# PEER gate softmax and key-index casts shared between the Vector and Scalar engines

A Trainium2 kernel in raw Bass, reviewed for correctness before it was run.

## The reference

~~~python
import math
import jax, jax.numpy as jnp
from jax import lax
import numpy as np
D_MODEL = 2048
BATCH = 1
SEQ = 256
DEPTH = 1
D_MIX = D_MODEL
D_CONV = D_MIX // 2
D_ATT = D_MIX - D_CONV
HEAD_DIM = 64
N_HEADS = D_ATT // HEAD_DIM
CONV_WIDTH = 31
IDX_HEADS = 16
IDX_DIM = 64
TOPK_MAX = 256
Q_BLOCK = 128
REL_BUCKETS = 32
REL_MAX_DIST = 128
PEER_HEADS = 8
PEER_KEYS = 128
PEER_N = PEER_KEYS * PEER_KEYS
PEER_DKEY = 256
PEER_TOPK = 16
PEER_BLOCK = 128
LN_EPS = 1e-5
ALPHA = (2.0 * DEPTH) ** 0.25
BETA = (8.0 * DEPTH) ** -0.25
COL_GLU = 2 * D_CONV
COL_Q = D_ATT
COL_K = D_ATT
COL_V = D_ATT
COL_QIDX = IDX_HEADS * IDX_DIM
COL_KIDX = IDX_DIM
COL_WIDX = IDX_HEADS
D_IN = COL_GLU + COL_Q + COL_K + COL_V + COL_QIDX + COL_KIDX + COL_WIDX
SPLITS = (COL_GLU,
          COL_GLU + COL_Q,
          COL_GLU + COL_Q + COL_K,
          COL_GLU + COL_Q + COL_K + COL_V,
          COL_GLU + COL_Q + COL_K + COL_V + COL_QIDX,
          COL_GLU + COL_Q + COL_K + COL_V + COL_QIDX + COL_KIDX)
kernel_name = "hymba_conformer_dsa_peer_deepnorm"
def layer_norm(x, g, b):
    xf = x.astype(jnp.float32)
    mu = jnp.mean(xf, axis=-1, keepdims=True)
    var = jnp.mean(jnp.square(xf - mu), axis=-1, keepdims=True)
    return ((xf - mu) * lax.rsqrt(var + LN_EPS) * g.astype(jnp.float32)
            + b.astype(jnp.float32)).astype(x.dtype)
def rel_bucket(dist):
    max_exact = REL_BUCKETS // 2
    d = jnp.maximum(dist, 0)
    large = max_exact + (jnp.log(jnp.maximum(d, 1).astype(jnp.float32) / max_exact)
                         / math.log(REL_MAX_DIST / max_exact)
                         * (REL_BUCKETS - max_exact)).astype(jnp.int32)
    large = jnp.minimum(large, REL_BUCKETS - 1)
    return jnp.where(d < max_exact, d, large)
def conv_group(a, dw_w, dw_b, cn_g, cn_b):
    h = a[..., :D_CONV] * jax.nn.sigmoid(a[..., D_CONV:])
    h = lax.conv_general_dilated(
        h, dw_w[:, None, :].astype(h.dtype), window_strides=(1,),
        padding=[(CONV_WIDTH - 1, 0)],
        dimension_numbers=('NWC', 'WIO', 'NWC'),
        feature_group_count=D_CONV) + dw_b
    h = layer_norm(h, cn_g, cn_b)
    return jax.nn.silu(h)
def dsa_attention(q, k, v, q_idx, k_idx, w_idx, rel_bias):
    B, S = q.shape[0], q.shape[1]
    n_sel = min(TOPK_MAX, S // 4)
    n_blocks = S // Q_BLOCK
    key_pos = jnp.arange(S, dtype=jnp.int32)
    scale = HEAD_DIM ** -0.5
    def block(i):
        t0 = i * Q_BLOCK
        qb = lax.dynamic_slice_in_dim(q, t0, Q_BLOCK, axis=1)
        qib = lax.dynamic_slice_in_dim(q_idx, t0, Q_BLOCK, axis=1)
        wb = lax.dynamic_slice_in_dim(w_idx, t0, Q_BLOCK, axis=1)
        q_pos = t0 + jnp.arange(Q_BLOCK, dtype=jnp.int32)
        causal = key_pos[None, :] <= q_pos[:, None]
        rel = jax.nn.relu(jnp.einsum('bthd,bsd->bths', qib, k_idx))
        score = jnp.einsum('bths,bth->bts', rel, wb).astype(jnp.float32)
        score = jnp.where(causal[None], score, -jnp.inf)
        _, sel = lax.top_k(score, n_sel)
        kg = jax.vmap(lambda kk, ii: kk[ii])(k, sel)
        vg = jax.vmap(lambda vv, ii: vv[ii])(v, sel)
        logits = jnp.einsum('bthd,btkhd->bhtk', qb, kg).astype(jnp.float32) * scale
        dist = q_pos[None, :, None] - sel
        bias = rel_bias.astype(jnp.float32)[rel_bucket(dist)]
        logits = logits + jnp.transpose(bias, (0, 3, 1, 2))
        logits = jnp.where((dist >= 0)[:, None], logits, -jnp.inf)
        p = jax.nn.softmax(logits, axis=-1).astype(v.dtype)
        return jnp.einsum('bhtk,btkhd->bthd', p, vg)
    out = lax.map(block, jnp.arange(n_blocks, dtype=jnp.int32))
    return jnp.transpose(out, (1, 0, 2, 3, 4)).reshape(B, S, N_HEADS * HEAD_DIM)
def peer(x, w_q, sub_keys, u_tab, v_tab):
    B, S, D = x.shape
    n_tok = B * S
    xt = x.reshape(n_tok, D)
    q = (xt @ w_q).reshape(n_tok, PEER_HEADS, 2, PEER_DKEY // 2)
    s = jnp.einsum('nhcd,hckd->nhck', q, sub_keys).astype(jnp.float32)
    s1, i1 = lax.top_k(s[:, :, 0], PEER_TOPK)
    s2, i2 = lax.top_k(s[:, :, 1], PEER_TOPK)
    cand_s = (s1[..., :, None] + s2[..., None, :]).reshape(n_tok, PEER_HEADS, PEER_TOPK * PEER_TOPK)
    cand_i = (i1[..., :, None] * PEER_KEYS + i2[..., None, :]).reshape(n_tok, PEER_HEADS, PEER_TOPK * PEER_TOPK)
    top_s, pos = lax.top_k(cand_s, PEER_TOPK)
    experts = jnp.take_along_axis(cand_i, pos, axis=-1)
    gates = jax.nn.softmax(top_s, axis=-1).astype(x.dtype)
    n_blocks = n_tok // PEER_BLOCK
    def block(i):
        t0 = i * PEER_BLOCK
        xb = lax.dynamic_slice_in_dim(xt, t0, PEER_BLOCK, axis=0)
        eb = lax.dynamic_slice_in_dim(experts, t0, PEER_BLOCK, axis=0)
        gb = lax.dynamic_slice_in_dim(gates, t0, PEER_BLOCK, axis=0)
        ub = u_tab[eb]
        h = jax.nn.gelu(jnp.einsum('td,thed->the', xb, ub), approximate=False)
        vb = v_tab[eb]
        return jnp.einsum('the,thed->td', gb * h, vb)
    out = lax.map(block, jnp.arange(n_blocks, dtype=jnp.int32))
    return out.reshape(B, S, D)
def setup_inputs(seed: int = 0) -> dict:
    key = jax.random.key(seed)
    ks = jax.random.split(key, 24)
    f32 = jnp.float32
    sd = D_MODEL ** -0.5
    def nrm(k, shape, s):
        return jax.random.normal(k, shape, f32) * s
    x = jax.random.normal(ks[0], (BATCH, SEQ, D_MODEL), f32)
    w_in = jnp.concatenate([
        nrm(ks[1], (DEPTH, D_MODEL, COL_GLU), sd),
        nrm(ks[2], (DEPTH, D_MODEL, COL_Q), sd),
        nrm(ks[3], (DEPTH, D_MODEL, COL_K), sd),
        nrm(ks[4], (DEPTH, D_MODEL, COL_V), sd * BETA),
        nrm(ks[5], (DEPTH, D_MODEL, COL_QIDX), sd),
        nrm(ks[6], (DEPTH, D_MODEL, COL_KIDX), sd),
        nrm(ks[7], (DEPTH, D_MODEL, COL_WIDX), sd),
    ], axis=-1)
    w_out = nrm(ks[8], (DEPTH, D_MIX, D_MODEL), BETA * D_MIX ** -0.5)
    b_out = nrm(ks[9], (DEPTH, D_MODEL), 0.01)
    dw_w = nrm(ks[10], (DEPTH, CONV_WIDTH, D_CONV), CONV_WIDTH ** -0.5)
    dw_b = nrm(ks[11], (DEPTH, D_CONV), 0.01)
    conv_ln_g = 1.0 + nrm(ks[12], (DEPTH, D_CONV), 0.01)
    conv_ln_b = nrm(ks[13], (DEPTH, D_CONV), 0.01)
    rel_bias = nrm(ks[14], (REL_BUCKETS, N_HEADS), 0.5)
    ln1_g = 1.0 + nrm(ks[15], (DEPTH, D_MODEL), 0.01)
    ln1_b = nrm(ks[16], (DEPTH, D_MODEL), 0.01)
    peer_wq = nrm(ks[17], (DEPTH, D_MODEL, PEER_HEADS * PEER_DKEY), sd)
    peer_sub_keys = nrm(ks[18], (DEPTH, PEER_HEADS, 2, PEER_KEYS, PEER_DKEY // 2), (PEER_DKEY // 2) ** -0.5)
    peer_u = nrm(ks[19], (DEPTH, PEER_N, D_MODEL), sd)
    peer_v = nrm(ks[20], (DEPTH, PEER_N, D_MODEL), BETA)
    ln2_g = 1.0 + nrm(ks[21], (DEPTH, D_MODEL), 0.01)
    ln2_b = nrm(ks[22], (DEPTH, D_MODEL), 0.01)
    return {"x": x, "w_in": w_in, "w_out": w_out, "b_out": b_out,
            "dw_w": dw_w, "dw_b": dw_b, "conv_ln_g": conv_ln_g, "conv_ln_b": conv_ln_b,
            "rel_bias": rel_bias, "ln1_g": ln1_g, "ln1_b": ln1_b,
            "peer_wq": peer_wq, "peer_sub_keys": peer_sub_keys,
            "peer_u": peer_u, "peer_v": peer_v, "ln2_g": ln2_g, "ln2_b": ln2_b}
def reference(x, w_in, w_out, b_out, dw_w, dw_b, conv_ln_g, conv_ln_b, rel_bias,
              ln1_g, ln1_b, peer_wq, peer_sub_keys, peer_u, peer_v, ln2_g, ln2_b):
    B, S, _ = x.shape
    for l in range(DEPTH):
        proj = x @ w_in[l]
        a_glu, q, k, v, q_idx, k_idx, w_idx = jnp.split(proj, SPLITS, axis=-1)
        conv_out = conv_group(a_glu, dw_w[l], dw_b[l], conv_ln_g[l], conv_ln_b[l])
        att_out = dsa_attention(
            q.reshape(B, S, N_HEADS, HEAD_DIM),
            k.reshape(B, S, N_HEADS, HEAD_DIM),
            v.reshape(B, S, N_HEADS, HEAD_DIM),
            q_idx.reshape(B, S, IDX_HEADS, IDX_DIM), k_idx, w_idx, rel_bias)
        mix = jnp.concatenate([conv_out, att_out], axis=-1) @ w_out[l] + b_out[l]
        x = layer_norm(ALPHA * x + mix, ln1_g[l], ln1_b[l])
        y = peer(x, peer_wq[l], peer_sub_keys[l], peer_u[l], peer_v[l])
        x = layer_norm(ALPHA * x + y, ln2_g[l], ln2_b[l])
    return x
_drawn_inputs = setup_inputs
def setup_inputs(seed=0):
    import zlib
    import numpy as np
    out = dict(_drawn_inputs(seed))
    spreads = {}
    factors = {'dw_b': 3.054, 'conv_ln_g': 4.06, 'conv_ln_b': 4.456, 'ln2_g': 5.523, 'ln2_b': 5.651}
    for name, (base, spread) in spreads.items():
        noise = np.random.default_rng([zlib.crc32(name.encode()), seed]).standard_normal(out[name].shape)
        drawn = base * np.exp(spread * noise) if base else spread * noise
        out[name] = __import__('jax').numpy.asarray(drawn.astype(out[name].dtype))
    for name, factor in factors.items():
        out[name] = (out[name] * factor).astype(out[name].dtype)
    return out
~~~

## The kernel before

This version passed the check below.

Parts that the change does not touch are left out, as marked.

~~~python
from contextlib import ExitStack
import concourse.bass as bass
import numpy as np
from concourse import mybir
F32 = mybir.dt.float32
I32 = mybir.dt.int32
U32 = mybir.dt.uint32
F32R = mybir.dt.float32r
BF16 = mybir.dt.bfloat16
ALU = mybir.AluOpType
ACT = mybir.ActivationFunctionType
AX = mybir.AxisListType
P = 128
D = 2048
S = 256
TI = S // P
KC = D // P
DC = D // 2
CC = DC // P
TAPS = 31
HD = 64
NH = 16
NSEL = 64
BUCKETS = 32
MAX_DIST = 128
PH = 8
PK = 128
TOP = 16
SLOTS = PH * TOP
EPS = 1e-5
ALPHA = 2.0 ** 0.25
NEG = -1.0e30
FILL = -1.0e37
TAKEN = -3.0e38
UNIT = 2048
QUARTER = UNIT // 4
WARM = 6
RING = 4
U_IDX, U_GLU, U_V, U_QK, U_OUT, U_WQ = 0, 8, 24, 32, 48, 64
U_END = U_WQ + 16
KWCOL = HD + NH
SKEW = S + P - 1
APART = P // NH
PLACES = 6
ALL = TI * SLOTS
WIDER_AT = 42
PLACE = [s % PLACES if s < WIDER_AT else (s - WIDER_AT + PLACES) % (PLACES + 1) for s in range(ALL)]
USES = [PLACE[:s + 1].count(PLACE[s]) for s in range(ALL)]
BEFORE_IT = [max((r for r in range(s) if PLACE[r] == PLACE[s]), default=-1) for s in range(ALL)]
TAIL = 2
PE_BANKS = 3
TAIL_BANKS = 2
UNITS = 3
QUERY_PARTS = 3
PARTS = 4
LATER = 2 * (PH - 2)
DENSE = 16
SKIP = PK * PK
DENSE_SLOT = [LATER * QUERY_PARTS + 4 + 5 * m // 4 for m in range(DENSE * PARTS)]
IDS_AT = 121
CHUNK = 16
CHUNKS = S // CHUNK
GATES_AT = 125
CHUNK_SLOTS = 3
ROW2_AT = GATES_AT + CHUNKS * CHUNK_SLOTS + 2
VALUES_AT = ROW2_AT + 1
ALONE = 50
ROW_OF = ([(0, j) for j in range(ALONE)] + [((n + 1) % 2, n // 2 + (n % 2) * ALONE) for n in range(2 * (SLOTS - ALONE))]
          + [(1, j) for j in range(SLOTS - ALONE, SLOTS)])
JOIN_AT = VALUES_AT + DENSE * PARTS
OUT_AT = JOIN_AT + 1
RANKED = [(0, 0), (0, 1), (1, 0), (0, 2), (1, 1), (0, 3), (0, 4), (1, 2), (0, 5), (1, 3), (0, 6), (1, 4), (0, 7),
          (1, 5), (1, 6), (1, 7)]
BEFORE = [(0, 0), (0, 1)]
ORDER = BEFORE + [(0, 2), (1, 0), (1, 1), (0, 3)] + RANKED[6:]
BLOCK_OF = [i * PH + h for i, h in RANKED]
UNIT_ORDER = [4, 5, 6, 8, 10, 12, 14, 7, 9, 11, 13, 15]
COUNTED = 4
COUNT_AT = 24
CHOSEN_AT = COUNT_AT + 1
PACE = 8
OUT_FIRST = (2, 0, 1, 3)
ASKED = [(0, 0), (0, 1), (1, 1), (1, 0)]
TURNED = ((0, 2, 1, 3), (0, 1, 2, 3))
HALF = P // 2
SPLIT = VALUES_AT
SPLIT_USES = [sum(SPLIT <= r and PLACE[r] == PLACE[s] for r in range(s + 1)) for s in range(ALL)]
FIRST_SPLIT = [min((ROW_OF[s][1] for s in range(SPLIT, ALL - TAIL) if ROW_OF[s][0] == i)) for i in range(TI)]
SPLIT_COL = [0, SLOTS - FIRST_SPLIT[0]]
SPLITS = SLOTS - FIRST_SPLIT[0] + SLOTS - FIRST_SPLIT[1]
TURN_AT = 123
def layer(nc, xT, x_tok, w_stream, w_kw, w_sub, conv_p, cln, bucket1h, rel_bias,
          b_out, ln1_col, ln_rows, uv_tab, dense_u, out):
    with ExitStack() as ctx:
        def sb(name, shape, dt=F32):
            return ctx.enter_context(nc.sbuf_tensor(name, shape, dt))
        def sem(name):
            return ctx.enter_context(nc.semaphore(name))
        psum = ctx.enter_context(nc.psum_tensor("psum", [P, 8, 512], F32))
# ... lines 100 to 105 left out
        KB = 1024
# ... lines 107 to 240 left out
        turned_rows = nc.dram_tensor("turned_rows", (NH, P, S), F32, kind="Internal").ap()
# ... lines 242 to 270 left out
        sig_done, glu_done, conv_done = sem("sig_done"), sem("glu_done"), sem("conv_done")
        v_copied = sem("v_copied")
        mean_done, centred, squared, var_done, sd_done, normed, conv_out = (
            sem(n) for n in ("mean_done", "centred", "squared", "var_done", "sd_done", "normed", "conv_out"))
        qk_copied, logit_done, logit_read, max_done, exp_done = (
            sem(n) for n in ("qk_copied", "logit_done", "logit_read", "max_done", "exp_done"))
        p_turned, pt_copied, pv_done, att_done = sem("turned"), sem("pt_copied"), sem("pv_done"), sem("att_done")
        att_turned, att_copied, mix_read = sem("att_turned"), sem("att_copied"), sem("mix_read")
        mix_done = sem("mix_done")
        var1, sd1, shift1, xn_dve, xn_act, xn_turned, x1_done = (
            sem(n) for n in ("var1", "sd1", "shift1", "xn_dve", "xn_act", "xn_turned", "x1_done"))
        q_done, q_copied, q_turned, q_keys_copied, key_done, key_copied = (
            sem(n) for n in ("q_done", "q_copied", "q_turned", "q_keys_copied", "key_done", "key_copied"))
        gate_sub, gate_exp, picked = sem("gate_sub"), sem("gate_exp"), sem("picked")
        bank_done = sem("bank_done")
        dense_in, v_dense_in = ([sem(f"{n}{k}") for k in range(2)] for n in ("dense_in", "v_dense_in"))
        dense_done, dense_copied, ids_turned, ids_copied, iota_made = (
            sem(n) for n in ("dense_done", "dense_copied", "ids_turned", "ids_copied", "iota_made"))
        joined, first_picked, apart_done = sem("joined"), sem("first_picked"), sem("apart_done")
        turn_ready, weight_whole = sem("turn_ready"), sem("weight_whole")
        v_half_in = [row_out, bias_in, b_in, wq_first_in, row_in, sub_in, row1_in]
        v_half_from = [16, 16, 16, 16, 16, 16, 32]
        counted, summed, chosen = sem("counted"), sem("summed"), sem("chosen")
        chunk_ready, chunk_done, chunk_mixed, v_dense_done = (
            sem(n) for n in ("chunk_ready", "chunk_done", "chunk_mixed", "v_dense_done"))
        gates_done, weight_done, y_last_done = sem("gates_done"), sem("weight_done"), sem("y_last_done")
        row2_done, row2_copied = sem("row2_done"), sem("row2_copied")
        wq_in = [sem(f"wq_in{k}") for k in range(UNITS)]
        unit_done, unit_copied, unit_scored, unit_keyed = (
            sem(n) for n in ("unit_done", "unit_copied", "unit_scored", "unit_keyed"))
        u_in = [sem(f"u_in{k}") for k in range(PLACES + 1)]
        v_in = [sem(f"v_in{k}") for k in range(TAIL)]
        dots_done, gelu_done, diag_done, y_done = (sem(n) for n in ("dots_done", "gelu_done", "diag_done", "y_done"))
        var2, sd2, res_done = sem("var2"), sem("sd2"), sem("res_done")
        total_step, conv_summed, sq_step, sq_summed = (sem(n) for n in ("total_step", "conv_summed", "sq_step", "sq_summed"))
        passed = {e: sem(f"passed_{e}") for e in ("pe", "act", "dve", "pool")}
        block = ctx.enter_context(nc.Block())
# ... lines 308 to 358 left out
        def _(pool):
# ... lines 360 to 380 left out
            pool.wait_ge(x_split, 4)
            pool.dma_start(bias, turned_rows.rearrange("h p s -> p h s")).then_inc(bias_in, 16)
            cut(masked, mask, NEG)
            pool.wait_ge(conv_done, 2)
# ... lines 385 to 418 left out
            for s in range(ALL):
                k = PLACE[s]
                i, j = ROW_OF[s]
                if s == 0:
                    pool.wait_ge(first_picked, 1)
                elif s == 1:
                    pool.wait_ge(picked, 1)
# ... lines 426 to 455 left out
        def _(pe):
# ... lines 457 to 722 left out
            def join():
                pe.wait_ge(y_last_done, JOIN_AT)
                for i in range(TI):
                    pe.matmul(bank(i, 2), ident_turned[:, :], y_third[:, i, :], start=False, stop=True, skip_group_check=True)
                    pe.matmul(bank(i, 3), ident_turned[:, :], y_last[:, i, :], start=False, stop=True, skip_group_check=True).then_inc(joined, 1)
            def unit_part(u, part):
                k = u % UNITS
# ... lines 730 to 766 left out
            def ids_turn():
                pe.wait_ge(picked, TI * PH)
                pe.wait_ge(gates_done, TI * PH)
                pe.wait_ge(dense_copied, DENSE)
                for a, t in enumerate((key_of[0], key_of[1], gate)):
# ... lines 772 to 832 left out
        def _(act):
# ... lines 834 to 837 left out
            def upper(u, k):
                act.wait_ge(w_in[k], (u - k) * (16 // RING) + 16)
                if not isinstance(u, int) or u >= RING:
                    act.wait_ge(w_used, u - (RING - 1))
                    if not isinstance(u, int):
                        act.sem_inc(passed["act"], 1)
                act.activation(w_hi[k], w_raw[k], ACT.Copy).then_inc(hi_done, 1)
            for q in range(4):
                act.wait_ge(x_in[q], 16)
                act.activation(xh[:, 4 * q:4 * q + 4, :], x_raw[:, 4 * q:4 * q + 4, :], ACT.Copy).then_inc(x_hi_done, 1)
            for q in range(4):
                part = slice(q * QUARTER, (q + 1) * QUARTER)
                act.wait_ge(w_in[0] if q == 3 else quarter_in[q], 16)
                act.activation(w_hi[0][:, part], w_raw[0][:, part], ACT.Copy).then_inc(hi_done if q == 3 else first_hi, 1)
            act.wait_ge(kw_done, 1)
            act.activation(widxT[:, :], ps[6][HD:KWCOL, 0:S], ACT.Copy).then_inc(widxT_copied, 1)
            for half in range(2):
                act.activation(kidxT[half * HD:(half + 1) * HD, :], ps[6][0:HD, 0:S], ACT.Copy).then_inc(kw_copied, 1)
            upper(1, 1)
            act.dma_start(conv_sb[:, :], conv_p).then_inc(small_in, 16)
# ... lines 858 to 860 left out
            act.wait_ge(widx_turned, 1)
            act.activation(widx[:, :], ps[5][:, 0:TI * NH], ACT.Copy).then_inc(kw_copied, 1)
            def relu(u):
                b = u % 2
# ... lines 865 to 870 left out
            act.wait_ge(row_done, 1)
            act.activation(dist_row[:, :], ps[7][:, 0:SKEW], ACT.Copy).then_inc(row_copied, 1)
            for u in range(CC):
                upper(u + 2, (u + 2) % RING)
                act.wait_ge(w_used, U_IDX + u + 1)
                if u >= 2:
                    act.wait_ge(score_done, u - 1)
                act.activation(qidx[u % 2][:, :], ps[u % 2][:, 0:S], ACT.Copy).then_inc(qidx_copied, 1)
                if u % RING:
                    relu(u - 1)
# ... lines 881 to 889 left out
            for n in range(2):
# ... lines 891 to 893 left out
                for i in range(TI):
                    act.activation(v_sb[:, i, n * 512:(n + 1) * 512], ps[2 * n + i][:, :], ACT.Copy).then_inc(v_copied, 1)
            upper(U_QK + 2, 2)
            def q_copy(hp):
# ... lines 898 to 901 left out
                act.wait_ge(logit_done, hp)
                act.activation(qT[:, :], ps[0][:, 0:S], ACT.Copy, scale=HD ** -0.5).then_inc(qk_copied, 1)
            def k_copy(hp):
                act.wait_ge(w_used, U_QK + 2 * hp + 2)
                act.activation(kT[:, :], ps[1][:, 0:S], ACT.Copy).then_inc(qk_copied, 1)
            def exps(hp):
                act.wait_ge(max_done, hp + 1)
# ... lines 909 to 913 left out
            def pt_copy(hp):
                act.wait_ge(p_turned, hp + 1)
                act.wait_ge(pv_done, hp + 1)
                act.activation(pT[0][:, :], ps[4][:, 0:2 * P], ACT.Copy).then_inc(pt_copied, 1)
                act.activation(pT[1][:, :], ps[5][:, :], ACT.Copy).then_inc(pt_copied, 1)
            def att_copy(hp):
                act.wait_ge(att_turned, hp + 1)
                act.activation(cat_h[:, CC + hp, :], ps[7][:, S:2 * S], ACT.Copy).then_inc(att_copied, 1)
            for hp in range(CC):
                q_copy(hp)
# ... lines 924 to 926 left out
                if hp == CC - 1:
                    act.wait_ge(var_done, 1)
                    act.activation(rstd_c[:, :], ps[7][:, 0:S], ACT.Sqrt, bias=eps[:, :]).then_inc(sd_done, 1)
                    for c in range(CC):
                        act.wait_ge(normed, c + 1)
                        act.activation(convT[:, c, :], convT[:, c, :], ACT.Silu, scale=cln_sb[:, c:c + 1],
                                       bias=cln_sb[:, CC + c:CC + c + 1]).then_inc(conv_out, 1)
                k_copy(hp)
                if hp:
# ... lines 936 to 950 left out
            for q in range(4):
                part = slice(q * QUARTER, (q + 1) * QUARTER)
                act.activation(w_hi[RING - 1][:, part], w_raw[RING - 1][:, part], ACT.Copy).then_inc(last_hi, 1)
            def sd_1(i):
                act.wait_ge(var1, i + 1)
                act.activation(sd[:, i:i + 1], mv[:, i, 1:2], ACT.Sqrt, bias=eps[:, :]).then_inc(sd1, 1)
            def norm_1(i, pieces):
                act.wait_ge(shift1, i + 1)
                for n in pieces:
                    x_n = x1[:, i, n * 512:(n + 1) * 512]
                    act.activation(x_n, x_n, ACT.Identity, scale=rstd[:, i:i + 1], bias=nmr[:, i:i + 1]).then_inc(xn_act, 1)
            def x1T_copy(i, banks):
                for m in banks:
# ... lines 964 to 968 left out
            def q_copy_tok(n):
                act.wait_ge(q_done, n + 1)
                act.activation(q_tok[n % 2][:, :], ps[n % 2][:, 0:2 * P], ACT.Copy).then_inc(q_copied, 1)
            def q_copy_keys(n):
                act.wait_ge(q_turned, n + 1)
                act.activation(q_keys[n % 2][:, :], ps[2 + n % 2][:, 0:2 * P], ACT.Copy).then_inc(q_keys_copied, 1)
            def key_copy(n):
                i, h = ASKED[n]
                act.wait_ge(key_done, n + 1)
                act.activation(key_sc[:, i, 2 * h:2 * h + 2, :], ps[2 + n % 2][:, 2 * P:4 * P].rearrange("p (c k) -> p c k", c=2),
                               ACT.Copy).then_inc(key_copied, 1)
            sd_1(0)
            norm_1(0, (2, 3))
# ... lines 982 to 984 left out
            key_copy(0)
            sd_1(1)
            norm_1(1, (2, 3))
            q_copy_tok(1)
            x1T_copy(1, (2, 3))
            def unit_copy(u):
                act.wait_ge(unit_done, u + 1)
                if u:
                    act.wait_ge(unit_scored, u)
                act.activation(qc, ps[0][:, 0:S], ACT.Copy).then_inc(unit_copied, 1)
            def unit_keys(u):
                act.wait_ge(unit_scored, u + 1)
                act.activation(key_sc[:, :, UNIT_ORDER[u], :], ps[2][:, 0:TI * PK].rearrange("p (i k) -> p i k", i=TI),
                               ACT.Copy).then_inc(unit_keyed, 1)
            def gate_exps(r):
                i, h = RANKED[r]
                act.wait_ge(gate_sub, r + 1)
                g = gate[:, i, h * TOP:(h + 1) * TOP]
                act.activation(g, g, ACT.Exp).then_inc(gate_exp, 1)
            def gelu(s):
                i, j = ROW_OF[s]
                act.wait_ge(dots_done, s + 1)
                act.activation(dots[:, s:s + 1], dots[:, s:s + 1], ACT.Gelu).then_inc(gelu_done, 1)
                if j % TOP == 0:
                    act.wait_ge(gates_done, ORDER.index((i, j // TOP)) + 1)
                act.wait_ge(gelu_done, s + 1)
                whole = act.activation(weight[:, s:s + 1], dots[:, s:s + 1], ACT.Identity, scale=row_gate[:, i, j:j + 1])
                if split(s):
                    whole.then_inc(weight_whole, 1)
                    if s == SPLIT:
                        act.wait_ge(turn_ready, 1)
                    act.wait_ge(weight_whole, s - SPLIT + 1)
                    c = split_col(s)
                    act.activation(weight_turned[HALF:P, c:c + 1], weight[0:HALF, s:s + 1], ACT.Copy)
                    act.activation(weight_turned[0:HALF, c:c + 1], weight[HALF:P, s:s + 1], ACT.Copy).then_inc(weight_done, 1)
                else:
                    whole.then_inc(weight_done, 1)
# ... lines 1022 to 1029 left out
            def row2_copy(m):
                act.wait_ge(row2_done, m + 1)
                act.activation(rows2[:, m // 4, m % 4 * 512:(m % 4 + 1) * 512], spare[m % 2], ACT.Copy).then_inc(row2_copied, 1)
            def dense_copy(v):
                act.wait_ge(dense_done, v + 1)
                if v == 0:
                    act.wait_ge(unit_scored, LATER)
                act.wait_ge(picked, ORDER.index(RANKED[v]) + 1)
                act.activation(mixed[:, BLOCK_OF[v], :], spare[v % 2][:, 0:S], ACT.Gelu).then_inc(dense_copied, 1)
            def ids_copy():
# ... lines 1040 to 1043 left out
            def apart(c, part):
# ... lines 1045 to 1049 left out
                for t in range(CHUNK * part // CHUNK_SLOTS, CHUNK * (part + 1) // CHUNK_SLOTS):
                    u = c * CHUNK + t
                    last = act.activation(first_key[c % 2][:, t, :], iota_wide, ACT.Square, bias=slot_key[1][:, u:u + 1])
                if part == CHUNK_SLOTS - 1:
                    last.then_inc(apart_done, 1)
            def sd_rows(i):
                act.wait_ge(var2, i + 1)
                act.activation(sd[:, i:i + 1], mv[:, i, 1:2], ACT.Sqrt, bias=eps[:, :]).then_inc(sd2, 1)
            gate_exps(0)
            gelu(0)
            q_copy_tok(2)
            q_copy_keys(1)
            gelu(1)
            key_copy(1)
            q_copy_tok(3)
            q_copy_keys(2)
            gelu(2)
            q_copy_keys(3)
            key_copy(2)
            key_copy(3)
            act.sem_inc(unit_copied, 1)
            act.sem_inc(unit_keyed, 1)
            for s in range(3, ALL):
                gelu(s)
                if s % QUERY_PARTS == 0 and 1 <= s // QUERY_PARTS <= LATER:
                    unit_copy(s // QUERY_PARTS - 1)
                if s % QUERY_PARTS == 2 and 1 <= s // QUERY_PARTS <= LATER:
                    unit_keys(s // QUERY_PARTS - 1)
                r, t = s // PACE + 1, s % PACE
                if t == 7 and r < TI * PH:
                    gate_exps(r)
                if s - 1 in DENSE_SLOT and DENSE_SLOT.index(s - 1) % PARTS == PARTS - 1:
                    dense_copy(DENSE_SLOT.index(s - 1) // PARTS)
                if s == IDS_AT + 1:
                    ids_copy()
                c = s - GATES_AT + CHUNK_SLOTS
                if 0 <= c < CHUNKS * CHUNK_SLOTS:
                    apart(c // CHUNK_SLOTS, c % CHUNK_SLOTS)
                if ROW2_AT < s <= ROW2_AT + 4:
                    for m in range(2):
                        row2_copy(2 * (s - ROW2_AT - 1) + m)
                if s == OUT_AT + 2:
                    sd_rows(0)
            sd_rows(1)
        @block.vector
        def _(dve):
            steps = [0]
            def link(ins):
# ... lines 1098 to 1105 left out
            dve.memset(scratch[:, 0:S], 0.0).then_inc(warm_up, 1)
            dve.sem_inc(glu_done, 4)
            dve.sem_inc(att_done, 1)
            dve.sem_inc(pv_done, 1)
# ... lines 1110 to 1114 left out
            def lower(u):
                k = u % RING
                dve.wait_ge(hi_done, u + 1)
                dve.tensor_tensor(w_lo[k], w_raw[k], w_hi[k].bitcast(F32), ALU.subtract).then_inc(lo_dve, 1)
            def x_lower(q):
                dve.wait_ge(x_hi_done, q + 1)
                dve.tensor_tensor(xl[:, 4 * q:4 * q + 4, :], x_raw[:, 4 * q:4 * q + 4, :], xh[:, 4 * q:4 * q + 4, :].bitcast(F32),
                                  ALU.subtract).then_inc(x_split, 1)
            def first_lower(q):
                part = slice(q * QUARTER, (q + 1) * QUARTER)
                dve.wait_ge(*((hi_done, 1) if q == 3 else (first_hi, q + 1)))
                dve.tensor_tensor(w_lo[0][:, part], w_raw[0][:, part], w_hi[0][:, part].bitcast(F32),
                                  ALU.subtract).then_inc(lo_dve if q == 3 else first_lo, 1)
            x_lower(0)
            x_lower(1)
# ... lines 1130 to 1199 left out
            def softmax_in(hp):
# ... lines 1201 to 1210 left out
                link(last)
                dve.tensor_scalar(nm[:, :], mx[:, :], -1.0, None, ALU.mult).then_inc(max_done, 1)
            def heads_out(hp):
                dve.wait_ge(pv_done, hp + 2)
# ... lines 1215 to 1219 left out
            def att_lower(hp):
                dve.wait_ge(att_copied, hp + 1)
                dve.tensor_tensor(cat_l[:, CC + hp, :], ps[7][:, S:2 * S], cat_h[:, CC + hp, :].bitcast(F32),
                                  ALU.subtract).then_inc(att_lo, 1)
            for hp in range(CC):
                for j in range(2):
# ... lines 1226 to 1248 left out
            for half in range(2):
                part = slice(half * (CC // 2), (half + 1) * (CC // 2))
                dve.wait_ge(conv_out, (half + 1) * (CC // 2))
                link(dve.tensor_copy(cat_h[:, part, :], convT[:, part, :]))
                dve.tensor_tensor(cat_l[:, part, :], convT[:, part, :], cat_h[:, part, :].bitcast(F32), ALU.subtract).then_inc(cat_lo, 1)
            lower(U_OUT + 2)
            att_lower(CC - 2)
# ... lines 1256 to 1301 left out
            for q in range(4):
                part = slice(q * QUARTER, (q + 1) * QUARTER)
                dve.wait_ge(last_hi, q + 1)
                dve.tensor_tensor(w_lo[RING - 1][:, part], w_raw[RING - 1][:, part], w_hi[RING - 1][:, part].bitcast(F32),
                                  ALU.subtract).then_inc(last_lo, 1)
            def norm_1(i):
                for n in range(2):
                    x_n = x1[:, i, n * 512:(n + 1) * 512]
                    dve.tensor_scalar(x_n, x_n, mv[:, i, 0:1], rstd[:, i:i + 1], ALU.subtract, ALU.mult).then_inc(xn_dve, 1)
            def x1T_copy(i):
                for m in range(2):
# ... lines 1313 to 1350 left out
            def first_keys_top():
                dve.wait_ge(key_copied, 1)
                i, h = RANKED[0]
                src = [key_sc[:, i, 2 * h + c, :] for c in range(2)]
                for c in range(2):
                    last = dve.max(val[c][:, 0:8], src[c])
                link(last)
                for c in range(2):
                    last = dve.max_index(idx[c][:, 0:8], val[c][:, 0:8], src[c])
                link(last)
                for c in range(2):
                    last = dve.tensor_copy(idxf[c][:, 0:1], idx[c][:, 0:1])
                link(last)
                dve.scalar_tensor_tensor(out=eid[:, 0:1], in0=idxf[0][:, 0:1], scalar=float(PK), in1=idxf[1][:, 0:1],
                                         op0=ALU.mult, op1=ALU.add).then_inc(first_picked, 1)
                for c in range(2):
                    last = dve.match_replace(sw2[c], val[c][:, 0:8], src[c], TAKEN)
                link(last)
                for c in range(2):
                    last = dve.max(val[c][:, 8:16], sw2[c])
                link(last)
                for c in range(2):
                    last = dve.max_index(idx[c][:, 8:16], val[c][:, 8:16], sw2[c])
                link(last)
            def sums_top(r):
                i, h = RANKED[r]
                link(dve.tensor_tensor(cand[0].rearrange("p (a b) -> p a b", a=TOP), across(val[0][:, :]), down(val[1][:, :]), ALU.add))
                link(top16([(gate[:, i, h * TOP:(h + 1) * TOP], pos[:, :], cand[0], cand[1])]))
            def hits():
                dve.tensor_scalar(posp[0][:, :], pos[:, :], 4, None, ALU.logical_shift_right)
                dve.tensor_scalar(posp[1][:, :], pos[:, :], TOP - 1, None, ALU.bitwise_and)
                for c in range(2):
                    last = dve.tensor_copy(idxf[c][:, :], idx[c][:, :])
                link(last)
                for c in range(2):
                    last = dve.tensor_copy(posf[c][:, :], posp[c][:, :])
                link(last)
                for c in range(2):
                    last = dve.tensor_tensor(hit[c], across(posf[c][:, :]), iota_v, ALU.is_equal)
                link(last)
            def experts(r):
                i, h = RANKED[r]
                q = i * PH + h
                pick = [t[:, i, h * TOP:(h + 1) * TOP] for t in key_of]
                for c in range(2):
                    last = dve.tensor_tensor(hit[c], hit[c], down(idxf[c][:, :]), ALU.mult)
                link(last)
                for c in range(2):
                    last = dve.tensor_reduce(pick[c], hit[c], AX.X, ALU.add)
                link(last)
                if (i, h) in BEFORE:
                    j = 1 if r == 0 else 0
                    dve.scalar_tensor_tensor(out=eid[:, q * TOP + j:(q + 1) * TOP], in0=pick[0][:, j:], scalar=float(PK),
                                             in1=pick[1][:, j:], op0=ALU.mult, op1=ALU.add).then_inc(picked, 1)
            def mark(i, h):
                q = i * PH + h
                first, second = (t[:, i, h * TOP:(h + 1) * TOP] for t in key_of)
                dve.scalar_tensor_tensor(out=posf[0][:, :], in0=first, scalar=float(PK), in1=second, op0=ALU.mult, op1=ALU.add)
                link(dve.tensor_tensor(hit[0], across(first), down(dense_key[:, :]), ALU.is_equal))
                link(dve.tensor_reduce(of_dense[:, :], hit[0], AX.X, ALU.add))
                if q == TI * PH - 1:
                    link(dve.scalar_tensor_tensor(out=last_f[:, :], in0=of_dense[:, TOP - TAIL:TOP], scalar=float(SKIP),
                                                  in1=posf[0][:, TOP - TAIL:TOP], op0=ALU.mult, op1=ALU.add))
                    for a in range(2):
                        link(dve.tensor_scalar(last_id[:, a, :], last_f[:, :], 2.0, float(a), ALU.mult, ALU.add))
                dve.scalar_tensor_tensor(out=eid[:, q * TOP:(q + 1) * TOP], in0=of_dense[:, :], scalar=float(SKIP),
                                         in1=posf[0][:, :], op0=ALU.mult, op1=ALU.add).then_inc(picked, 1)
            def divide(i, h):
                g, r = (t[:, i, h * TOP:(h + 1) * TOP] for t in (gate, row_gate))
                link(dve.scalar_tensor_tensor(out=r, in0=of_dense[:, :], scalar=0.5, in1=g, op0=ALU.is_lt, op1=ALU.mult))
                dve.tensor_tensor(g, g, of_dense[:, :], ALU.mult).then_inc(gates_done, 1)
            def popularity(i, h):
                link(dve.max(best8[i][:, :], key_sc[:, i, 2 * h, :]))
                link(dve.scalar_tensor_tensor(out=popular[:, :], in0=key_sc[:, i, 2 * h, :], scalar=best8[i][:, COUNTED - 1:COUNTED],
                                              in1=popular[:, :], op0=ALU.is_ge, op1=ALU.add))
            def choose():
                dve.wait_ge(summed, 1)
                link(dve.scalar_tensor_tensor(out=popular[:, :], in0=iota_wide, scalar=-1.0 / PK, in1=ps[3][:, 0:PK],
                                              op0=ALU.mult, op1=ALU.add))
                link(top16([(dense_count[:, :], dense_key_i[:, :], popular[:, :], ones[:, :])]))
                dve.tensor_copy(dense_key[:, :], dense_key_i[:, :]).then_inc(chosen, 1)
                dve.wait_ge(chosen, 1)
            def gates_in(r):
                i, h = RANKED[r]
                g = gate[:, i, h * TOP:(h + 1) * TOP]
                link(dve.tensor_copy(gsum[:, h:h + 1], g[:, 0:1]))
                dve.tensor_scalar(g, g, gsum[:, h:h + 1], None, ALU.subtract).then_inc(gate_sub, 1)
            def gates_out(r):
                i, h = RANKED[r]
                g = gate[:, i, h * TOP:(h + 1) * TOP]
                dve.wait_ge(gate_exp, r + 1)
                link(dve.tensor_reduce(gsum[:, h:h + 1], g, AX.X, ALU.add))
                link(dve.reciprocal(ginv[:, h:h + 1], gsum[:, h:h + 1]))
                link(dve.tensor_scalar(g, g, ginv[:, h:h + 1], None, ALU.mult))
                if (i, h) in BEFORE:
                    link(dve.tensor_copy(row_gate[:, i, h * TOP:(h + 1) * TOP], g))
                    dve.memset(g, 0.0).then_inc(gates_done, 1)
                elif r >= 4:
                    divide(i, h)
            def dot(s):
                k = PLACE[s]
                dve.wait_ge(u_in[k], 16 * USES[s])
                if s == PLACES:
                    dve.wait_ge(key_copied, len(ASKED))
                if s > PLACES:
                    dve.wait_ge(dots_done, s)
                dve.tensor_tensor_reduce(row[k][:, 0:D] if s < PLACES or s >= SPLIT else product, row[k][:, 0:D], x1[:, ROW_OF[s][0], :], 1.0, 0.0, ALU.mult, ALU.add,
                                         dots[:, s:s + 1]).then_inc(dots_done, 1)
            def add_last(s):
                i, k = ROW_OF[s][0], PLACE[s]
# ... lines 1461 to 1488 left out
            def chunk(c):
# ... lines 1490 to 1494 left out
                square = [P, CHUNK, DENSE]
                dve.wait_ge(apart_done, c + 1)
                dve.tensor_scalar(first_key[c % 2], first_key[c % 2], 0.0, None, ALU.is_equal)
                link(dve.tensor_tensor(dense_gate[c % 2], second.rearrange("p (t o) -> p t o", o=1).to_broadcast(square),
# ... lines 1499 to 1507 left out
                link(dve.bn_stats(stats[:, n, :], bank(i, n)))
            def row_mean(i):
                dve.bn_aggr(mv[:, i, :], stats[:, 0:4, :]).then_inc(var2, 1)
                dve.wait_ge(var2, i + 1)
            def centre(i, n):
                link(dve.scalar_tensor_tensor(out=x1[:, i, n * 512:(n + 1) * 512], in0=bank(i, n), scalar=mv[:, i, 0:1],
                                              in1=rows2[:, 0, n * 512:(n + 1) * 512], op0=ALU.subtract, op1=ALU.mult))
            def scale(i, n):
                if n == 0:
                    dve.wait_ge(sd2, i + 1)
                    link(dve.reciprocal(rstd[:, i:i + 1], sd[:, i:i + 1]))
                x_n = x1[:, i, n * 512:(n + 1) * 512]
                dve.scalar_tensor_tensor(out=x_n, in0=x_n, scalar=rstd[:, i:i + 1], in1=rows2[:, 1, n * 512:(n + 1) * 512],
                                         op0=ALU.mult, op1=ALU.add).then_inc(res_done, 1)
            def residual_last(i):
                link(dve.tensor_scalar(y_last[:, i, :], x1[:, i, 3 * 512:D], ALPHA, None, ALU.mult))
            first_keys_top()
            sums_top(0)
            hits()
            experts(0)
            last_strip(1)
            norm_1(1)
            gates_in(0)
            x1T_copy(1)
            for s in range(ALL - TAIL):
                dot(s)
                if ALONE <= s <= JOIN_AT:
                    add_last(s - 1)
                if s == 0:
                    dve.wait_ge(xn_turned, 8)
                    x1_gain(1)
                    gates_out(0)
                    for i in range(TI):
                        residual_last(i)
                r, t = s // PACE + 1, s % PACE
                if t == 0 and 1 <= r - 1 < TI * PH:
                    gates_out(r - 1)
                if r < TI * PH:
                    if t == 2:
                        keys_top(r)
                    if t == 3:
                        sums_top(r)
                    if t == 5:
                        hits()
                    if t == 6:
                        experts(r)
                        if r >= 4:
                            mark(*RANKED[r])
                        gates_in(r)
                if s == 1:
                    dve.wait_ge(iota_made, 1)
                    dve.tensor_copy(iota_wide, iota_wide_i)
                    dve.memset(ones[:, :], 1.0)
                    link(dve.memset(popular[:, :], 0.0))
                if s == 4:
                    dve.wait_ge(key_copied, len(ASKED))
                    popularity(1, 0)
                    popularity(1, 1)
                for h in range(2, PH):
                    u = UNIT_ORDER.index(2 * h)
                    if s == QUERY_PARTS * u + QUERY_PARTS + 3:
                        dve.wait_ge(unit_keyed, u + 2)
                        for i in range(TI):
                            if (i, h) not in BEFORE:
                                popularity(i, h)
                if s == COUNT_AT:
                    dve.sem_inc(counted, 1)
                if s == CHOSEN_AT:
                    choose()
# ... lines 1577 to 1583 left out
                if s == TURN_AT:
                    dve.wait_ge(picked, TI * PH)
                    turn_tables()
                if s == SPLIT:
# ... lines 1588 to 1593 left out
                if s == OUT_AT:
                    dve.wait_ge(v_dense_done, DENSE)
                    dve.wait_ge(joined, 1)
                for n in range(4):
                    if s == OUT_AT + n // 2:
# ... lines 1599 to 1632 left out
def kernel(x, w_in, w_out, b_out, dw_w, dw_b, conv_ln_g, conv_ln_b, rel_bias,
# ... lines 1634 to 1670 left out
    for name, a in ins.items():
        a = np.ascontiguousarray(a)
        arrays[f"in_{name}"] = a
        args[name] = nc.dram_tensor(f"in_{name}", a.shape, mybir.dt.from_np(a.dtype), kind="ExternalInput").ap()
    args["out"] = nc.dram_tensor("out_dram", (S, D), F32, kind="ExternalOutput").ap()
# ... lines 1676 to 1679 left out
~~~

## The change

The change takes small operations off the busy Vector engine in the PEER selection pipeline. The gate softmax no longer subtracts its maximum in a separate step: `sums_top` leaves the negated top score in `nm`, and the Scalar engine applies it as the bias of `Exp` and returns the row sum through `accum_out`. For every block but the first, the integer-to-float copies of the key indices and positions also move to the Scalar engine as `pos_casts`. A new semaphore, `pos_cast`, hands them back to `hits(r)`.

~~~diff
--- before.py
+++ after.py
@@ -285,9 +285,9 @@
         bank_done = sem("bank_done")
         dense_in, v_dense_in = ([sem(f"{n}{k}") for k in range(2)] for n in ("dense_in", "v_dense_in"))
         dense_done, dense_copied, ids_turned, ids_copied, iota_made = (
             sem(n) for n in ("dense_done", "dense_copied", "ids_turned", "ids_copied", "iota_made"))
-        joined, first_picked, apart_done = sem("joined"), sem("first_picked"), sem("apart_done")
+        joined, first_picked, apart_done, pos_cast = sem("joined"), sem("first_picked"), sem("apart_done"), sem("pos_cast")
         turn_ready, weight_whole = sem("turn_ready"), sem("weight_whole")
         v_half_in = [row_out, bias_in, b_in, wq_first_in, row_in, sub_in, row1_in]
         v_half_from = [16, 16, 16, 16, 16, 16, 32]
         counted, summed, chosen = sem("counted"), sem("summed"), sem("chosen")
@@ -999,9 +999,15 @@
             def gate_exps(r):
                 i, h = RANKED[r]
                 act.wait_ge(gate_sub, r + 1)
                 g = gate[:, i, h * TOP:(h + 1) * TOP]
-                act.activation(g, g, ACT.Exp).then_inc(gate_exp, 1)
+                act.activation(g, g, ACT.Exp, bias=nm[:, 0:1], accum_out=gsum[:, h:h + 1]).then_inc(gate_exp, 1)
+            def pos_casts(r):
+                act.wait_ge(gate_sub, r + 1)
+                for c in range(2):
+                    act.activation(idxf[c][:, :], idx[c][:, :], ACT.Copy)
+                    last = act.activation(posf[c][:, :], posp[c][:, :], ACT.Copy)
+                last.then_inc(pos_cast, 1)
             def gelu(s):
                 i, j = ROW_OF[s]
                 act.wait_ge(dots_done, s + 1)
                 act.activation(dots[:, s:s + 1], dots[:, s:s + 1], ACT.Gelu).then_inc(gelu_done, 1)
@@ -1075,8 +1081,10 @@
                     unit_copy(s // QUERY_PARTS - 1)
                 if s % QUERY_PARTS == 2 and 1 <= s // QUERY_PARTS <= LATER:
                     unit_keys(s // QUERY_PARTS - 1)
                 r, t = s // PACE + 1, s % PACE
+                if t == 4 and r < TI * PH:
+                    pos_casts(r)
                 if t == 7 and r < TI * PH:
                     gate_exps(r)
                 if s - 1 in DENSE_SLOT and DENSE_SLOT.index(s - 1) % PARTS == PARTS - 1:
                     dense_copy(DENSE_SLOT.index(s - 1) // PARTS)
@@ -1375,17 +1383,22 @@
             def sums_top(r):
                 i, h = RANKED[r]
                 link(dve.tensor_tensor(cand[0].rearrange("p (a b) -> p a b", a=TOP), across(val[0][:, :]), down(val[1][:, :]), ALU.add))
                 link(top16([(gate[:, i, h * TOP:(h + 1) * TOP], pos[:, :], cand[0], cand[1])]))
-            def hits():
+                dve.tensor_scalar(nm[:, 0:1], gate[:, i, h * TOP:h * TOP + 1], -1.0, None, ALU.mult)
                 dve.tensor_scalar(posp[0][:, :], pos[:, :], 4, None, ALU.logical_shift_right)
-                dve.tensor_scalar(posp[1][:, :], pos[:, :], TOP - 1, None, ALU.bitwise_and)
-                for c in range(2):
-                    last = dve.tensor_copy(idxf[c][:, :], idx[c][:, :])
-                link(last)
-                for c in range(2):
-                    last = dve.tensor_copy(posf[c][:, :], posp[c][:, :])
-                link(last)
+                link(dve.tensor_scalar(posp[1][:, :], pos[:, :], TOP - 1, None, ALU.bitwise_and))
+                dve.sem_inc(gate_sub, 1)
+            def hits(r):
+                if r:
+                    dve.wait_ge(pos_cast, r)
+                else:
+                    for c in range(2):
+                        last = dve.tensor_copy(idxf[c][:, :], idx[c][:, :])
+                    link(last)
+                    for c in range(2):
+                        last = dve.tensor_copy(posf[c][:, :], posp[c][:, :])
+                    link(last)
                 for c in range(2):
                     last = dve.tensor_tensor(hit[c], across(posf[c][:, :]), iota_v, ALU.is_equal)
                 link(last)
             def experts(r):
@@ -1429,18 +1442,12 @@
                                               op0=ALU.mult, op1=ALU.add))
                 link(top16([(dense_count[:, :], dense_key_i[:, :], popular[:, :], ones[:, :])]))
                 dve.tensor_copy(dense_key[:, :], dense_key_i[:, :]).then_inc(chosen, 1)
                 dve.wait_ge(chosen, 1)
-            def gates_in(r):
-                i, h = RANKED[r]
-                g = gate[:, i, h * TOP:(h + 1) * TOP]
-                link(dve.tensor_copy(gsum[:, h:h + 1], g[:, 0:1]))
-                dve.tensor_scalar(g, g, gsum[:, h:h + 1], None, ALU.subtract).then_inc(gate_sub, 1)
             def gates_out(r):
                 i, h = RANKED[r]
                 g = gate[:, i, h * TOP:(h + 1) * TOP]
                 dve.wait_ge(gate_exp, r + 1)
-                link(dve.tensor_reduce(gsum[:, h:h + 1], g, AX.X, ALU.add))
                 link(dve.reciprocal(ginv[:, h:h + 1], gsum[:, h:h + 1]))
                 link(dve.tensor_scalar(g, g, ginv[:, h:h + 1], None, ALU.mult))
                 if (i, h) in BEFORE:
                     link(dve.tensor_copy(row_gate[:, i, h * TOP:(h + 1) * TOP], g))
@@ -1522,13 +1529,12 @@
             def residual_last(i):
                 link(dve.tensor_scalar(y_last[:, i, :], x1[:, i, 3 * 512:D], ALPHA, None, ALU.mult))
             first_keys_top()
             sums_top(0)
-            hits()
+            hits(0)
             experts(0)
             last_strip(1)
             norm_1(1)
-            gates_in(0)
             x1T_copy(1)
             for s in range(ALL - TAIL):
                 dot(s)
                 if ALONE <= s <= JOIN_AT:
@@ -1547,14 +1553,13 @@
                         keys_top(r)
                     if t == 3:
                         sums_top(r)
                     if t == 5:
-                        hits()
+                        hits(r)
                     if t == 6:
                         experts(r)
                         if r >= 4:
                             mark(*RANKED[r])
-                        gates_in(r)
                 if s == 1:
                     dve.wait_ge(iota_made, 1)
                     dve.tensor_copy(iota_wide, iota_wide_i)
                     dve.memset(ones[:, :], 1.0)
~~~

## The check

The check is the build for the chip, then a run in the instruction-level simulator with its race detector on. The run must end, and the outputs must be finite and agree with the reference within bounds. The ways it can end:

A. it passes
B. a data race: two accesses to the same memory (SBUF, PSUM or DRAM) that nothing orders, a PSUM bank conflict among them
C. a semaphore race: a wait that different increments can meet, or an increment or clear that is not ordered with a wait and can change what the wait sees
D. deadlock or hang: instructions wait on each other for ever, whether the build finds the cycle, the simulator stops, or the run times out
E. NaN or inf turns up in an output or on the way
F. wrong values: finite, but they differ from the reference by more than the check allows
G. a read of memory that was never written or still holds another tile's data, or an access out of bounds
H. the build refuses the kernel: no space, an operand or instruction that the hardware rules do not allow, or a check of the builder such as low-precision accumulation
I. the chip stops the program with an error

## The review, before the run

**`gate_sub`.** It now comes from `dve.sem_inc(gate_sub, 1)`, a sequencer increment that by itself proves no completion. The line before it is `link(dve.tensor_scalar(posp[1]...))`, so Vector has waited for its last write. The earlier `nm` and `posp[0]` writes precede that one in order. `counted` is raised the same way after linked work. There is one increment per `sums_top`, r = 0..15, and the waits are `r + 1`. Both Scalar consumers only need the value reached.

**`pos_cast`.** `pos_casts(r)` runs at s = 8(r-1)+4, so s = 4, 12, ..., 116 for r = 1..15, one increment each. `hits(r)` waits for r and r = 0 keeps the Vector copies, so the counts match. The increment sits on the last of four in-order activations.

**`nm`.** It is written by `sums_top(r)` at slot 8(r-1)+3 and read by `gate_exps(r)` in Scalar's t = 7 slot. The next write is at slot 8r+3. `gates_out(r)` at slot 8r waits `gate_exp, r + 1`, so the overwrite is ordered. For r = 0, `gates_out(0)` at s = 0 precedes `sums_top(1)` at s = 3. The attention use of `nm` ended long before.

**`gsum`.** Column h serves both row tiles. `gates_out(r)` reads it after `gate_exp` and links the reciprocal. The next `Exp` needs the `gate_sub` raised at slot 8r+3, so there is no overlap.

**`idx`, `posp`, `idxf`.** Scalar reads `idx` and `posp` after `gate_sub`. Vector rewrites them only in round r+1, after `hits(r)` waited. `idxf` is read by linked work in `experts(r)` before the next `gate_sub`.

**`posf[0]`, the least trusted place.** `mark` also writes and reads it. For r >= 4 it runs at t = 6, after `hits(r)` and before the next `gate_sub`, which is safe. The two delayed marks, (0,2) and (1,0), sit in omitted lines after `choose()` at s = 25. They must finish before the (1,1) mark at s = 30. They cannot follow `hits(4)` at s = 29, because they overwrite `hit[0]`.

At slots 25 to 27 they are safe. Scalar reaches `pos_casts(4)` only after `gelu(28)` waits `dots_done` 29, and dot 28 is issued after slot 27's work. A mark at slot 28 would race with the casts. Consecutive slots right after `choose()` are the natural layout, and Pool wants the (0,2) ids early.

**Deadlock.** Vector slot s+1 now waits on Scalar iteration s at t = 4. The older waits at t = 0 on t = 7 are just as tight.
- `gelu(32)` needs three `gates_done`, available before slot 32. `gelu(48)` needs six, reached at slot 40.
- `dense_copy(v)` runs at s = 44+5v and, for v >= 4, needs the pick from slot 8v-2. The worst case is v = 15, 119 against 118. To precede `pos_casts(r)` with v >= r would need r >= 16, which never occurs.
- `unit_copy` and `unit_keys` wait on PE work from earlier slots.

**Numerics.** `gate[...h*TOP]` is the maximum, so Exp(g - max) is unchanged. The Trainium skill's page "ScalarE: Activation LUTs" gives func(scale·in + bias), with scale and bias as per-partition operands and an accumulator output. `accum_out` replaces the reduce. Indices and positions below 128 and 16 bits of range stay exact in fp32.

**Build.** Integer input to a Scalar Copy should convert on read, as it did on Vector. One more semaphore is needed. The reuse in `v_half_in` hints at a tight budget, and the Trainium skill's "Trainium Architecture" page counts 256 per core. The visible declarations come to roughly a hundred, so one more probably fits.

Chances: A 0.70, B 0.10, C 0.03, D 0.03, E 0.02, F 0.03, G 0.01, H 0.07, I 0.01.

Forecast: A

## The result

The version passed the check. It also gave the right result on a Trainium2 chip.

## Which parts matter

Each of these was run through the same check:

- the change without its part at lines 1003 to 1079 (from `act.activation(g, g, ACT.Exp).then_inc(gate_exp, 1)`) of the kernel before: read memory that it had not written, or went out of bounds ("RuntimeError: Attempt to read data for sbuf tensor gsum (id: 87) accessed memory that's uninitialized")

## Why

**The row sum has one writer and the wait covers it.** The change removes both old writers of `gsum`, the `tensor_copy` in `gates_in` and the `tensor_reduce` in `gates_out`. In the printed code the one writer left is `accum_out=gsum[:, h:h + 1]` on the `Exp`, with `then_inc(gate_exp, 1)` on the same instruction.

`gates_out(r)` waits `gate_exp, r + 1` before its reciprocal. The run without the Scalar part shows the dependence: the old `Exp` still raised `gate_exp`, but the read of `gsum` met memory that was never written. In code order the first such read is in `gates_out(0)`, in slot 0. `pos_cast` would also never rise in that version, but its first waiter is `hits(1)` in slot 5, later in Vector's code, so the read fails first.

**The hand-over to Scalar.** `sums_top` writes `nm`, `posp[0]` and `posp[1]`, links the last and then does `dve.sem_inc(gate_sub, 1)`. A bare increment proves no completion; the link before it does, and the two earlier writes go through the same in-order engine. The kernel already used this shape, for example `link(last)` after a pair of copies. Dropping that link would leave `gate_sub` itself no proof that the positions are written (not run).

**The hand-over back.** `pos_casts(r)` runs at s = 8(r-1)+4 and is the r-th increment of `pos_cast`. `hits(r)` waits for r at slot 8(r-1)+5, and `hits(0)` keeps the Vector copies. Waiting for r + 1 would stop Vector at `hits(r)`, since the next cast needs a later `gate_sub` (not run).

**No cycle.** In slot 8(r-1)+5 Vector issues `dot` and then waits in `hits(r)`. The cast it waits for comes after `gelu(8(r-1)+4)`, whose one wait on Vector's work is for the dot of the slot before. The cast's own wait is for the `gate_sub` of slot 8(r-1)+3, and a `unit_copy` or `unit_keys` between the two waits on `unit_done` or `unit_scored`, whose producers are not printed. With the casts at t = 6, Scalar would first wait in `gelu` for the dot of slot 6, which Vector issues only after `hits(r)`; that would be a deadlock (not run).

**Reuse.** `sums_top(r+1)` overwrites `nm` at slot 8r+3, after `gates_out(r)` at slot 8r has waited for the `Exp`. `idx` and `posp` are rewritten only in round r+1, after `hits(r)` has waited. Scalar may write `idxf` and `posf` for round r+1 only after `gate_sub` reaches r+2, which follows the linked reads in `hits(r)` and `experts(r)` and, for r >= 4, the `mark` at t = 6.

**Numbers.** The top score is first in `gate`, so g + (-max) is the subtraction that was there before. Indices are below 128 and split positions below 16, so the casts are exact. The sum may add in another order, and the check accepted it.

**Not settled.** The delayed marks of (0,2) and (1,0) also use `posf[0]`, and their slots lie in lines not printed, as do the bodies of `link` and `keys_top`. The pass says they do not race. No run tests `pos_casts` apart from the `accum_out` change, and none removes the link or a wait.

## On a chip

The right result on a Trainium2 chip covers that execution only. Per the Trainium skill's "PSUM — Partial Sum Buffer" page, a sequencer-only increment can fire while earlier engine work is in flight, so the order of `gate_sub` on hardware rests on the linked wait before it in the code. A simulator pass alone does not measure that timing.

## The review in hindsight

The forecast was right. The deciding steps were the counts: fifteen casts at s = 4, 12, ..., 116 against `hits(r)` waiting for r, and `gates_out(r)` at slot 8r ahead of the next write of `nm` at slot 8r+3. The review also saw that `sem_inc` proves no completion by itself and rested the hand-over on the link before it. "`accum_out` replaces the reduce" fits the pass, and the run with the part left out shows that nothing else wrote `gsum` before that read.

It named the delayed marks on `posf[0]` as least trusted and bounded them: slots 25 to 27 are safe because Scalar reaches `pos_casts(4)` only after `gelu(28)`. The pass fits that.

One sentence is loose: "Indices and positions below 128 and 16 bits of range" should say indices below 128, positions below 256 before the split and below 16 after it. The conclusion that the casts are exact stands.

## What to carry to other kernels

When an accumulator output replaces a reduction, list every remaining writer of the sum: here leaving out the new writer made the reciprocal read memory that was never written, although the semaphore still arrived. When work moves to another engine, count the increments per trip and place the producer's loop position against the waiter's. A sequencer-only increment that hands over data needs a completed wait that covers that data, or an explicit drain, before it.
